# A change to a kernel

A Trainium2 kernel in raw Bass. Each change is traced through the code before it is run; then its result is given, and at the end why.

## The inputs

From the reference program:

~~~python
D_MODEL = 1024
BATCH = 1
SEQ = 256
DEPTH = 2
GRID_W = 64
ROPE_THETA = 10000.0
Q_BLOCK = 128
EPS = 1e-6
PLE_DIM = 256
MLA_HEADS = 8
MLA_Q_LORA = 256
MLA_KV_LORA = 128
MLA_NOPE = 64
MLA_ROPE = 32
MLA_V = 64
GLA_HEADS = 4
GLA_DK = 64
GLA_DV = 128
GLA_GATE_RANK = 16
GLA_GATE_NORM = 16.0
GLA_CHUNK = 64
GQA_HEADS = 16
GQA_KV_HEADS = 4
GQA_HEAD_DIM = 64
N_EXPERTS = 16
EC_CAPACITY_FACTOR = 2
EXPERT_FF = 1024
D_MIX = MLA_HEADS * MLA_V + GLA_HEADS * GLA_DV
EVEN_SPLITS = (MLA_Q_LORA, MLA_KV_LORA, MLA_ROPE,
               GLA_HEADS * GLA_DK, GLA_HEADS * GLA_DK, GLA_HEADS * GLA_DV,
               2 * GLA_GATE_RANK, GLA_HEADS * GLA_DV)
ODD_SPLITS = (GQA_HEADS * GQA_HEAD_DIM, GQA_KV_HEADS * GQA_HEAD_DIM, GQA_KV_HEADS * GQA_HEAD_DIM)
N_EVEN = (DEPTH + 1) // 2
N_ODD = DEPTH // 2
DEEPNORM_ALPHA = (2.0 * DEPTH) ** 0.25
DEEPNORM_BETA = (8.0 * DEPTH) ** -0.25
HEAD_DIM = 64
RET_HEADS = (3 * D_MODEL // 8) // HEAD_DIM
RET_CHUNK = 256
MOBA_TOPK = 3
def setup_inputs(seed=0):
    out = dict(first_inputs(seed))
    for name, value in second_inputs(seed + 1).items():
        if name != "x":
            out[name + "_2"] = value
    return out
def setup_inputs(seed=0):
    import zlib
    import numpy as np
    out = dict(_drawn_inputs(seed))
    spreads = {}
    factors = {'mla_q_norm': 8.0,
     'mla_kv_norm': 8.0,
     'gla_gate_w_fwd': 3.378,
     'gla_gate_b_fwd': 6.922,
     'gla_gate_w_bwd': 3.218,
     'gla_gate_b_bwd': 6.989,
     'gla_norm': 8.0,
     'gqa_q_norm': 8.0,
     'gqa_k_norm': 8.0,
     'ple_gate_b': 8.0,
     'ffn1_norm_2': 3.975,
     'conv_b_2': 2.946,
     'conv_ln_g_2': 28.35,
     'conv_ln_b_2': 26.001,
     'ffn2_norm_2': 5.069,
     'final_norm_2': 7.46,
     'mix_norm_2': 3.729}
    for name, (base, spread) in spreads.items():
        noise = np.random.default_rng([zlib.crc32(name.encode()), seed]).standard_normal(out[name].shape)
        drawn = base * np.exp(spread * noise) if base else spread * noise
        out[name] = __import__('jax').numpy.asarray(drawn.astype(out[name].dtype))
    for name, factor in factors.items():
        out[name] = (out[name] * factor).astype(out[name].dtype)
    return out
~~~

## The kernel

This version passes the check below. Parts that the changes do not touch are left out, as marked.

~~~python
import concourse.bass as bass
import concourse.mybir as mybir
import numpy as np
from concourse.alu_op_type import AluOpType as ALU
F32 = mybir.dt.float32
BF16 = mybir.dt.bfloat16
I32 = mybir.dt.int32
F32R = mybir.dt.float32r
ACT = mybir.ActivationFunctionType
AX = mybir.AxisListType.X
P = 128
SEQ = 256
TILES = SEQ // P
D = 1024
DC = D // P
# ... lines 16 to 37 left out
EXPERTS, FF, PLE_DIM = 16, 1024, 256
CAP = 2 * SEQ // EXPERTS
QUADS = 4
QW = FF // QUADS
# ... lines 42 to 46 left out
F_GROUPS = D_FF // FG
# ... lines 48 to 79 left out
class Signal:
    def __init__(self, nc, name):
        self.sem = nc.alloc_semaphore(name)
        self.base = 0
    def at(self, n):
        return self.base + n
    def advance(self, n):
        self.base += n
class Chain:
    def __init__(self, nc, name):
        self.sem = nc.alloc_semaphore(name)
# ... lines 91 to 95 left out
class WeightStream:
    def __init__(self, nc, ring):
        self.ring = ring
        self.arrived = [nc.alloc_semaphore(f"weights_arrived_{s}") for s in range(WEIGHT_SLOTS)]
        self.used = nc.alloc_semaphore("weights_used")
# ... lines 101 to 103 left out
    def add(self, loads, index, n_loads=1):
# ... lines 105 to 116 left out
    def issue(self, sp):
        for u in range(self.issued, min(self.taken + WEIGHT_SLOTS, len(self.units))):
            if u >= WEIGHT_SLOTS:
                sp.wait_ge(self.used, u - WEIGHT_SLOTS + 1)
# ... lines 121 to 126 left out
def plan_weights(nc, stream, t):
    def matrix(w, n, leading=0):
        widths = [min(BANK, n - n0) for n0 in range(0, n, BANK)]
        for i, width in enumerate(widths):
# ... lines 131 to 135 left out
            stream.add(loads, n0)
# ... lines 137 to 143 left out
    def experts(layer):
# ... lines 145 to 156 left out
        for e in range(EXPERTS):
            for part in parts:
                stream.add(part, e)
    def ffn(which, layer):
        wg, wu, wd = (t[f"ffn{which}_{k}_2"] for k in ("wg", "wu", "wd"))
        def up(slot, f0):
            halves = slot.rearrange("p (h c f) -> p h c f", h=2, c=DC)
            return [(halves[:, h], w[layer, :, bass.ds(f0, FG)].rearrange("(c p) f -> p c f", p=P))
                    for h, w in enumerate((wg, wu))]
# ... lines 166 to 168 left out
        for i in range(F_GROUPS):
            stream.add(up, i * FG, 2)
            stream.add(down, i * FG)
    for layer in range(DEPTH):
        if layer % 2 == 0:
            matrix(t["w_in_even"][0], EVEN_IN)
            stream.add(up_projections, 0, 2)
# ... lines 176 to 179 left out
        stream.add(ple_projection, layer)
        experts(layer)
    for layer in range(DEPTH):
        ffn(1, layer)
        matrix(t["w_in_2"][layer], IN_2, 2 * CONV_W)
        matrix(t["w_out_2"][layer], D)
        ffn(2, layer)
def build_program(nc, t, out):
    address = {}
    def sb(name, *dims, dtype=F32):
        made = nc.alloc_sbuf_tensor(name, [P, *dims], dtype)
        address[name] = nc.sbuf_base - int(np.prod(dims)) * (2 if dtype == BF16 else 4)
        return made
    ring = sb("weight_ring", WEIGHT_SLOTS, SLOT)
# ... lines 194 to 199 stand in the diff
    rope_mla = sb("rope_mla", TILES, 2, ROPE_A // 2)
    rope_gqa = sb("rope_gqa", TILES, 2, HD // 2)
    causal, group_mean = chunk_masks[:, 0, :], chunk_masks[:, 1, :]
    zeros_bf = sb("zeros_bf", BANK, dtype=BF16)
    half_power = sb("half_power", 32)
    norm_cols = sb("norm_cols", DC)
    routers = sb("routers", DEPTH, DC, EXPERTS)
    stat = sb("stat", 128)
    arena_size = 18552
    arena = sb("arena", arena_size)
    def over(name, below, word, *dims):
# ... lines 211 to 217 stand in the diff
                                   for i, part in enumerate(("hi", "lo")))
                             for name, at in (("w", PARTS_AT), ("gate_w", 0)))
    ONE_HOT_AT, REST_AT, ROUTER_AT, SQUARES_AT = 12544, 8192, 15712, 14336
    rows_hi, rows_lo = over("rows_hi", "x_cols", 0, TILES, D), over("rows_lo", "arena", REST_AT, TILES, D)
    router_hi, router_lo = (over(f"router_{part}", "arena", ROUTER_AT + i * DC * EXPERTS, DC, EXPERTS)
                            for i, part in enumerate(("hi", "lo")))
    one_hot = over("one_hot", "arena", ONE_HOT_AT, TILES, EXPERTS * CAP)
    up_hi, up_lo = over("up_hi", "arena", 0, 2, 2, DC, P), over("up_lo", "arena", 4096, 2, 2, DC, P)
    down_hi, down_lo = over("down_hi", "arena", 8192, 2, D), over("down_lo", "arena", 10240, 2, D)
    hid_hi, hid_lo = over("hid_hi", "arena", 12288, 2, SEQ), over("hid_lo", "arena", 12800, 2, SEQ)
    ps = nc.alloc_psum_tensor("psum", [P, 8, BANK], F32)
    signals = {}
    def signal(name):
        if name not in signals:
            signals[name] = Signal(nc, name)
        return signals[name]
    dve_chain, act_chain, pool_chain = (Chain(nc, n) for n in ("dve_chain", "act_chain", "pool_chain"))
    stream = WeightStream(nc, ring)
    plan_weights(nc, stream, t)
    params = signal("params_loaded")
    setup_loaded = signal("setup_loaded")
    routers_loaded = signal("routers_loaded")
    params_count = [0]
    class Arena:
        def __init__(self, at=0):
            self.at = at
        def take(self, *dims):
            n = int(np.prod(dims))
            assert self.at + n <= arena_size, (self.at, n)
# ... lines 247 to 284 left out
    def column_steps(src, high, low, gain=None, root_diag=None, roots_ready=None, rows_ready=None):
# ... lines 286 to 288 left out
        def turn(pe):
            setup_ready(pe)
            if roots_ready is not None:
# ... lines 292 to 299 left out
            for a in range(TILES):
                if rows_ready is not None:
# ... lines 302 to 306 left out
        def keep_high(act):
            if gain is not None:
                act.wait_ge(gains_loaded.sem, gains_loaded.at(16))
            for b in range(DC // 2):
                act.wait_ge(turned.sem, turned.at(b + 1))
                if gain is None:
# ... lines 313 to 318 left out
        def keep_low(dve):
            for b in range(DC // 2):
# ... lines 321 to 323 left out
                if gain is None:
# ... lines 325 to 332 left out
    def close_columns():
        signal("columns_turned").advance(DC // 2), signal("columns_high_kept").advance(DC // 2)
        columns_made.advance(DC // 2)
    def columns_ready(engine, banks=DC // 2):
        engine.wait_ge(columns_made.sem, columns_made.at(banks - DC // 2))
    def to_columns(block, src, high, low, first_high, load, first_low=None, rows_ready=None, cast_first=False):
# ... lines 339 to 353 left out
        def _(dve):
            keep_low(dve)
            if first_low is not None:
                first_low(dve)
        close_columns()
    class PartedProducts:
        def __init__(self, first, n, x_high, x_low, banks, parts=w_parts, freed=None,
                     x_made=None):
            self.first, self.n, self.x_high, self.x_low, self.banks, self.freed = first, n, x_high, x_low, banks, freed
# ... lines 363 to 369 left out
        def raw(self, i, half):
            n = DC // 2 * self.width(i)
            return stream.slot(self.first + i)[:, half * n:(half + 1) * n]
        def part_high(self, act, i, half):
            k = 2 * i + half
            if half == 0:
                stream.wait(act, self.first + i)
# ... lines 377 to 380 left out
        def part_low(self, dve, i, half):
            src = self.raw(i, half)
            dve.wait_ge(self.high.sem, self.high.at(2 * i + half + 1))
            dve.tensor_tensor(self.w_lo[:, half, 0:src.shape[-1]], src, self.w_hi[:, half, 0:src.shape[-1]].bitcast(F32),
                              ALU.subtract).then_inc(self.low.sem if half == 0 else stream.used, 1)
        def first_high(self, act):
            self.part_high(act, 0, 0), self.part_high(act, 0, 1)
        def products(self, pe, i, only=None):
            width = self.width(i)
            for half in (range(2) if only is None else (only,)):
                high, low = (w[:, half, 0:DC // 2 * width].rearrange("p (c n) -> p c n", c=DC // 2) for w in
                             (self.w_hi, self.w_lo))
                for w_part, x_parts in ((high, (self.x_high, self.x_low)), (low, (self.x_high,))):
                    if w_part is high:
                        pe.wait_ge(self.high.sem, self.high.at(2 * i + half + 1))
                        if i == 0 and self.x_made is not None:
                            pe.wait_ge(self.x_made.sem, self.x_made.at(half + 1))
                        elif i == 0:
                            columns_ready(pe, DC // 4 * (half + 1))
                    elif half == 0:
                        pe.wait_ge(self.low.sem, self.low.at(i + 1))
                    else:
                        pe.wait_ge(stream.used, self.first + i + 1)
                    for a in range(TILES):
                        k = TILES * i + a
                        if self.freed is not None and half == 0 and w_part is high and k >= len(self.banks):
                            pe.wait_ge(self.freed.sem, self.freed.at(k - len(self.banks) + 1))
                        for c in range(DC // 2):
                            cc = half * DC // 2 + c
                            for x_part in x_parts:
                                last = pe.matmul(ps[:, self.banks[k % len(self.banks)], 0:width],
                                                 x_part[:, cc, a * P:(a + 1) * P], w_part[:, c, :],
                                                 start=cc == 0 and w_part is high and x_part is self.x_high,
                                                 stop=cc == DC - 1 and w_part is low)
# ... lines 415 to 417 left out
        def close(self):
            self.high.advance(2 * self.units), self.low.advance(self.units), self.done.advance(2 * self.units)
    def projection(n, banks=(4, 5, 6, 7, 0, 1, 2, 3)):
        return PartedProducts(stream.taken, n, x_hi, x_lo, banks, freed=signal("projection_kept"))
    def project(block, job, dst, leading=0, extra=None, activated=None, more_loads=None):
# ... lines 423 to 427 left out
        def _(sp):
            stream.issue(sp)
            if more_loads is not None:
# ... lines 431 to 437 left out
        def _(act):
            def keep(i):
                job.wait(act, i)
                n0 = i * BANK - leading if i * BANK >= leading else n - leading + i * BANK
                for a in range(TILES):
                    bank = ps[:, banks[(TILES * i + a) % len(banks)], 0:job.width(i)]
                    split, function = activated.get(n0, (0, None))
                    if function is None:
# ... lines 446 to 467 left out
        freed.advance(units * TILES)
    def inverse_root(pool, dst, sums, count):
        n = dst.shape[-1]
        pool_chain.link(pool, pool.tensor_scalar(dst, sums, 1.0 / count, EPS, ALU.mult, ALU.add))
        return pool.tensor_tensor(dst, dst, half_power[:, 0:n], ALU.pow)
    def rotate(engine, first, second, cos, sin, scratch, chain=dve_chain):
        fs, sc, fc, ss = scratch
        engine.tensor_tensor(fc, first, cos, ALU.mult)
        engine.tensor_tensor(ss, second, sin, ALU.mult)
        engine.tensor_tensor(fs, first, sin, ALU.mult)
        chain.link(engine, engine.tensor_tensor(sc, second, cos, ALU.mult))
        engine.tensor_tensor(first, fc, ss, ALU.subtract)
        return engine.tensor_tensor(second, fs, sc, ALU.add)
    def norm_stats(dve, y, stats, h, a):
        return dve.bn_stats(stats[:, a, 6 * h:6 * h + 6], y[:, a, h * BANK:(h + 1) * BANK])
    def layer_norm_steps(dve, y, stats, wanted, got, centred):
# ... lines 484 to 490 left out
        for a in range(TILES):
# ... lines 492 to 494 left out
            dve.tensor_tensor(x[:, a, :], y[:, a, :], ln_params[:, 1, :], ALU.add).then_inc(x_written.sem, 1)
    def tile_ready(engine, a):
        engine.wait_ge(x_written.sem, x_written.at(a + 1 - TILES))
    def layer_norm_root(pool, stats, wanted, got):
        pool.wait_ge(wanted.sem, wanted.at(1))
        root = stats[:, :, 14:15]
        pool_chain.link(pool, pool.tensor_scalar(root, stats[:, :, 13:14], 1.0, EPS, ALU.mult, ALU.add))
# ... lines 502 to 509 left out
    def mix_products(job):
# ... lines 511 to 513 left out
        def dve_side(dve):
            for k in range(4):
                if k < 2:
                    chunks = slice(4 * k, 4 * k + 4)
                    dve_chain.link(dve, dve.tensor_copy(x_hi[:, chunks, :], mix_cols[:, chunks, :]))
                    dve.tensor_tensor(mix_lo[:, chunks, :], mix_cols[:, chunks, :], x_hi[:, chunks, :].bitcast(F32),
# ... lines 520 to 522 left out
    def mix_out_norm(block):
        wanted, got, centred = (signal(s) for s in ("root_wanted", "root_ready", "tile_centred"))
        job = PartedProducts(stream.take(2), D, x_hi, mix_lo, range(4), x_made=signal("mix_parts_made"))
# ... lines 526 to 541 left out
        def _(dve):
            dve_side(dve)
            params_ready(dve)
            for h in range(2):
                job.wait(dve, h)
                cols = slice(h * BANK, (h + 1) * BANK)
                for a in range(TILES):
                    last = dve.scalar_tensor_tensor(out=y[:, a, cols], in0=x[:, a, cols], scalar=ALPHA,
                                                    in1=ps[:, 2 * h + a, :], op0=ALU.mult, op1=ALU.add)
# ... lines 551 to 559 left out
        job.x_made.advance(2), wanted.advance(1), got.advance(1), centred.advance(1)
        x_written.advance(TILES)
        return gate_job
    def attention(heads, q_of, k_of, v_of, mix_head, scale, masked, mem, beside=None):
# ... lines 564 to 575 left out
        with nc.Block() as block:
# ... lines 577 to 618 left out
            def _(dve):
                def peaks(h):
                    dve.wait_ge(scores.sem, scores.at(h + 1))
                    src = ps[:, h % deep, :].rearrange("p (a k) -> p a k", a=TILES)
                    if masked:
# ... lines 624 to 626 left out
                        for a in range(TILES):
                            last = dve.tensor_tensor(e_buf[:, h % deep, a, a * P:(a + 1) * P],
                                                     src[:, a, a * P:(a + 1) * P], causal, ALU.add)
                        dve_chain.link(dve, last)
                        for a in range(TILES):
                            last = dve.tensor_reduce(small[:, h % deep, a, 0:1], e_buf[:, h % deep, a, 0:keys(a)], AX,
# ... lines 633 to 653 left out
            def _(act):
# ... lines 655 to 674 left out
                def store(h):
                    act.wait_ge(summed.sem, summed.at(h + 1))
                    act.copy(mix_cols[:, (mix_head + h) // 2, :], ps[:, 6 + h // 2 % 2, 0:SEQ]).then_inc(stored.sem, 1)
# ... lines 678 to 706 left out
    def latent_attention(h):
# ... lines 708 to 733 left out
        with nc.Block() as block:
# ... lines 735 to 744 left out
            def _(act):
# ... lines 746 to 768 left out
                for a in range(TILES):
                    if a == 0:
                        act.wait_ge(ready.sem, ready.at(1))
                    else:
                        act.wait_ge(stream.used, unit + 1)
# ... lines 774 to 794 left out
            def _(pe):
# ... lines 796 to 817 left out
                for a in range(TILES):
# ... lines 819 to 827 left out
                    last.then_inc(ready.sem if a == 0 else stream.used, 1)
# ... lines 829 to 836 left out
            def _(dve):
# ... lines 838 to 851 left out
                dve.scalar_tensor_tensor(out=soft, in0=log_a, scalar=-2.0, in1=logits, op0=ALU.mult,
                                         op1=ALU.add).then_inc(logits_taken.sem, 1)
# ... lines 854 to 873 left out
    def gla(h, base, log_a, gain):
# ... lines 875 to 895 left out
        with nc.Block() as block:
# ... lines 897 to 900 left out
            def _(pe):
# ... lines 902 to 942 left out
                for a in range(TILES):
                    for hd in range(GLA_HEADS):
# ... lines 945 to 949 left out
                        for d in range(2):
                            pe.matmul(ps[:, bank, cols], att[:, 2 * d + hh, 2 * pr + a, :],
                                      h[:, a, O_GV + hd * DV:O_GV + (hd + 1) * DV], start=d == 0, stop=False,
                                      skip_group_check=True)
# ... lines 954 to 966 left out
            def _(act):
                act.activation(gate, h[:, :, O_GR:O_GR + GLA_HEADS * DV], ACT.Silu).then_inc(silus.sem, 1)
# ... lines 969 to 1085 left out
    def odd_mixer(block):
# ... lines 1087 to 1122 left out
        def sum_heads(dve, g):
            n = TILES * group_heads[g]
            dve.wait_ge(squared.sem, squared.at(g + 1))
            dve.tensor_reduce(stat_of(g, 0), squares[:, 0:n * HD].rearrange("p (h d) -> p h d", d=HD), AX,
                              ALU.add).then_inc(summed.sem, 1)
# ... lines 1128 to 1210 left out
    def experts(block, layer, job, next_high):
# ... lines 1212 to 1214 left out
        assert mem.at == REST_AT
# ... lines 1216 to 1218 left out
        silu_g = mem.take(QW)
        hidden = mem.take(QW)
# ... lines 1221 to 1223 left out
        assert loop_end == ONE_HOT_AT
# ... lines 1225 to 1235 left out
        assert mem.at == ROUTER_AT and ROUTER_AT + 2 * DC * EXPERTS <= GATE_LOW_AT
# ... lines 1237 to 1239 left out
        four_hot = [mix_cols[:, :, :].rearrange("p c q -> p (c q)"), Arena(GATE_LOW_AT).take(DC * SEQ)]
# ... lines 1241 to 1276 left out
        def _(pe):
            passes = ((router_hi, gate_hi), (router_hi, gate_lo), (router_lo, gate_hi))
            columns_ready(pe)
            pe.wait_ge(router_low_kept.sem, router_low_kept.at(1))
            for c in range(DC):
                for k, (w_part, x_part) in enumerate(passes):
                    last = pe.matmul(ps[0:EXPERTS, 0, 0:SEQ], w_part[:, c, :], x_part[:, c, :],
                                     start=c == 0 and k == 0, stop=c == DC - 1 and k == len(passes) - 1)
# ... lines 1285 to 1310 left out
            for c in range(DC):
                if c >= 4:
                    pe.wait_ge(kept.sem, kept.at(c - 3))
                for a in range(TILES):
                    for part in (rows_hi, rows_lo):
                        last = pe.matmul(ps[:, c % 4, :], part[:, a, bass.ds(c, P, DC)], one_hot[:, a, :],
                                         start=a == 0 and part is rows_hi,
                                         stop=a == TILES - 1 and part is rows_lo)
# ... lines 1319 to 1333 left out
            for h in range(2):
                for a in range(TILES):
# ... lines 1336 to 1339 left out
                    last.then_inc(stream.used if (h, a) == (1, 1) else ple_v.sem, 1)
# ... lines 1341 to 1363 left out
        def _(dve):
# ... lines 1365 to 1371 left out
            dve_chain.link(dve, dve.tensor_reduce(top, lg, AX, ALU.max))
            dve.tensor_tensor(aff, lg, wide(top), ALU.subtract).then_inc(maxed.sem, 1)
            dve.wait_ge(exped.sem, exped.at(1))
            dve_chain.link(dve, dve.tensor_reduce(total, aff, AX, ALU.add))
# ... lines 1376 to 1389 left out
            dve_chain.link(dve, dve.tensor_tensor_scan(rank[0:EXPERTS, :], ones[0:EXPERTS, :],
                                                       chosen[0:EXPERTS, :], 0.0, ALU.mult, ALU.add))
# ... lines 1392 to 1414 left out
            for h in range(2):
                for a in range(TILES):
                    cols = slice(h * BANK, (h + 1) * BANK)
                    dve.tensor_tensor(rest[:, a, cols], bias[:, cols], ps[:, 4 + 2 * h + a, :],
                                      ALU.add).then_inc(biased.sem, 1)
            for h in range(2):
                for a in range(TILES):
                    dve.wait_ge(ple_s.sem, ple_s.at(2 * h + a + 1))
                    if (h, a) == (1, 1):
                        dve.wait_ge(stream.used, ple_unit + 1)
# ... lines 1425 to 1432 left out
        for s in (logits, affs, turned, ranked, turned_back, hot, exped, ple_p, ple_pk, logit_rows, logit_kept,
                  router_high, router_low_kept):
            s.advance(1)
        job.close()
        rows_high.advance(1), maxed.advance(1), ones_made.advance(1), four.advance(2)
        biased.advance(4), ple_s.advance(4), ple_v.advance(3), ple_added.advance(1)
        gathered.advance(DC), kept.advance(DC), spread_s.advance(EXPERTS // 2), spread_kept.advance(EXPERTS // 2)
        first = stream.take(6 * EXPERTS)
        assert stream.issued == first + WEIGHT_SLOTS
        token_set, back_set, silued, hid, h_turned, h_kept, part_0, part_1 = (signal(s) for s in (
            "expert_tokens_set", "scatter_rows_set", "expert_gates_activated", "expert_hidden_ready",
            "expert_hidden_turned", "expert_hidden_kept", "partial_0_kept", "partial_1_kept"))
        used = stream.used
# ... lines 1446 to 1448 left out
        def _(sp):
            with sp.Fori(0, EXPERTS - 1) as e:
                for k in range(6):
                    sp.wait_ge(used, e * 6 + (first + k + 1))
                    stream.load(sp, first + k, e + 1)
            stream.issued = first + 6 * EXPERTS
            stream.issue(sp)
        @block.tensor
        def _(pe):
            pe.wait_ge(spread_kept.sem, spread_kept.at(0))
            for b in range(4):
                pe.matmul(ps[:, b, :], zeros_bf[:, 0:P], zeros_bf[:, :], start=True, stop=False,
                          skip_group_check=True)
            pe.wait_ge(ple_added.sem, ple_added.at(0))
            with pe.Fori(0, EXPERTS) as e:
                pe.wait_ge(token_set.sem, e + token_set.at(1))
                for k in range(4):
                    u = first + k
# ... lines 1467 to 1473 left out
                    last.then_inc(used, 1)
                pe.wait_ge(hid.sem, e + hid.at(1))
                for i in range(2):
                    last = pe.transpose(ps[:, 4, i * P:(i + 1) * P], hidden[:, bass.ds(i, P, 2)], ident[:, :])
                last.then_inc(h_turned.sem, 1)
                pe.wait_ge(h_kept.sem, e + h_kept.at(1))
                for k in range(2):
                    u = first + 4 + k
# ... lines 1482 to 1490 left out
                    last.then_inc(used, 1)
                pe.wait_ge(back_set.sem, e + back_set.at(1))
                for h, part in enumerate((part_0, part_1)):
                    pe.wait_ge(part.sem, e + part.at(1))
                    for a in range(TILES):
                        last = pe.matmul(ps[:, 2 * h + a, :], back_now[:, a * P:(a + 1) * P],
                                         partial[:, h * BANK:(h + 1) * BANK], start=False, stop=False,
                                         skip_group_check=True)
                    last.then_inc(scattered.sem, 1)
        @block.scalar
        def _(act):
            with act.Fori(0, EXPERTS) as e:
                act.wait_ge(used, e * 6 + (first + 2))
                act.activation(silu_g, ps[:, 4, 0:QW], ACT.Silu).then_inc(silued.sem, 1)
                act.wait_ge(h_turned.sem, e + h_turned.at(1))
                act.copy(hc, ps[:, 4, 0:2 * P].rearrange("p (i q) -> p i q", i=2)).then_inc(h_kept.sem, 1)
                act.wait_ge(used, e * 6 + (first + 6))
                act.copy(partial[:, 0:BANK], ps[:, 6, :]).then_inc(part_0.sem, 1)
        @block.vector
        def _(dve):
            dve.wait_ge(ple_added.sem, ple_added.at(0))
            for a in range(TILES):
                last = dve.scalar_tensor_tensor(out=rest[:, a, :], in0=x[:, a, :], scalar=ALPHA, in1=rest[:, a, :],
                                                op0=ALU.mult, op1=ALU.add)
            dve_chain.link(dve, last)
            with dve.Fori(0, EXPERTS) as e:
                dve.wait_ge(silued.sem, e + silued.at(1))
                dve.wait_ge(used, e * 6 + (first + 4))
                dve.tensor_tensor(hidden, silu_g, ps[:, 5, 0:QW], ALU.mult).then_inc(hid.sem, 1)
                dve.wait_ge(used, e * 6 + (first + 6))
                dve.tensor_copy(partial[:, BANK:], ps[:, 7, :]).then_inc(part_1.sem, 1)
        @block.gpsimd
        def _(pool):
            pool.wait_ge(kept.sem, kept.at(0))
            pool.wait_ge(spread_kept.sem, spread_kept.at(0))
            with pool.Fori(0, EXPERTS) as e:
                pool.wait_ge(used, e * 6 + (first - 2))
                pool.tensor_copy(tokens_now.rearrange("p c (u s) -> p c u s", u=1),
                                 picked_cols[:, :, bass.ds(e, 1), :]).then_inc(token_set.sem, 1)
                pool.wait_ge(used, e * 6 + (first + 1))
                pool.tensor_copy(back_now.rearrange("p (u q) -> p u q", u=1),
                                 spread_back[:, bass.ds(e, 1), :]).then_inc(back_set.sem, 1)
        for s in (token_set, back_set, silued, hid, h_turned, h_kept, part_0, part_1):
            s.advance(EXPERTS)
        scattered.advance(2 * EXPERTS)
# ... lines 1536 to 1538 left out
        def _(dve):
            params_ready(dve)
            for h in range(2):
                dve.wait_ge(scattered.sem, scattered.at(h + 1 - 2))
                for a in range(TILES):
                    cols = slice(h * BANK, (h + 1) * BANK)
                    last = dve.tensor_tensor(rest[:, a, cols], rest[:, a, cols], ps[:, 2 * h + a, :], ALU.add)
# ... lines 1546 to 1557 left out
        wanted.advance(1), got.advance(1), centred.advance(1)
        x_written.advance(TILES)
# ... lines 1560 to 1567 left out
    def rms_columns(block, gain_row, diag_at, more_high=None, more_params=()):
        root_diag = Arena(diag_at).take(TILES, P)
        rooted, spread_out = signal("root_ready"), signal("root_diagonals_ready")
        turn, keep_high, keep_low = column_steps(x, x_hi, x_lo, gain=norm_cols, root_diag=root_diag,
                                                 roots_ready=spread_out)
        @block.sync
        def _(sp):
            columns_ready(sp)
# ... lines 1576 to 1585 left out
        def _(act):
            sum_squares(act)
            keep_high(act)
            if more_high is not None:
# ... lines 1590 to 1600 left out
            inverse_root(pool, square_roots, square_sums, D).then_inc(rooted.sem, 1)
        rooted.advance(1), spread_out.advance(1), squared.advance(1), gains_loaded.advance(16)
        close_columns()
    def ffn_up_weights(unit):
        return stream.slot(unit).rearrange("p (h c f) -> p h c f", h=2, c=DC)
    def first_ffn_high(act):
        stream.wait(act, stream.taken)
        act.copy(up_hi[:, 0], ffn_up_weights(stream.taken)[:, :, :, 0:P]).then_inc(signal("up_high_kept").sem, 1)
    def ffn(block, gain_row, next_high):
        mem = Arena(13312)
        silu_g = mem.take(2, SEQ)
        hidden = mem.take(2, SEQ)
        steps_total = 2 * F_GROUPS
        first = stream.taken
        used = stream.used
# ... lines 1616 to 1621 stand in the diff
        def shifted(r, per_trip, value):
            return value if isinstance(r, int) else r * per_trip + value
        def up_weights(k):
            return ffn_up_weights(first + k // 2 * 2)[:, :, :, k % 2 * P:k % 2 * P + P]
        def down_weights(k):
            return stream.slot(first + k // 2 * 2 + 1)[:, k % 2 * D:(k % 2 + 1) * D]
        def arrived(engine, u, r):
            value = stream.value[u]
            step = stream.value[u + WEIGHT_SLOTS] - value if u + WEIGHT_SLOTS < first + 2 * F_GROUPS else 0
            engine.wait_ge(stream.arrived[u % WEIGHT_SLOTS], shifted(r, step, value))
        rms_columns(block, gain_row, arena_size - TILES * P)
        stream.take(2 * F_GROUPS)
        assert stream.issued == first + WEIGHT_SLOTS
        def all_steps(engine, step, last, before_loop=None):
            step(0, 0), step(1, 0)
            if before_loop is not None:
                before_loop()
            with engine.Fori(0, trips) as r:
                for k in range(2, 2 + body):
                    step(k, r)
            for k in range(2 + trips * body, last):
                step(k, 0)
        @block.sync
        def _(sp):
            def reload(u, r):
                sp.wait_ge(used, r * WEIGHT_SLOTS + (u - WEIGHT_SLOTS + 1))
# ... lines 1648 to 1650 left out
            with sp.Fori(0, loads) as r:
                for k in range(WEIGHT_SLOTS):
                    reload(first + WEIGHT_SLOTS + k, r)
            stream.issued = first + WEIGHT_SLOTS * (loads + 1)
            stream.issue(sp)
        @block.tensor
        def _(pe):
            def clear_sums():
                for b in range(4):
                    pe.matmul(ps[:, b, :], zeros_bf[:, 0:P], zeros_bf[:, :], start=True, stop=False,
                              skip_group_check=True)
            def down(k, r):
                f = k % 2
                if f == 0:
                    pe.wait_ge(lo_down.sem, shifted(r, body // 2, lo_down.at(k // 2 + 1)))
                else:
                    pe.wait_ge(used, shifted(r, body, first + k // 2 * 2 + 2))
                pe.wait_ge(made.sem, shifted(r, 3 * body, made.at(3 * k + 3)))
                for a in range(TILES):
                    rows = slice(a * P, (a + 1) * P)
                    for x_part, w_part in ((hid_hi, down_hi), (hid_hi, down_lo), (hid_lo, down_hi)):
                        for h in range(2):
                            last = pe.matmul(ps[:, 2 * h + a, :], x_part[:, f, rows],
                                             w_part[:, f, h * BANK:(h + 1) * BANK], start=False, stop=False,
                                             skip_group_check=True)
                last.then_inc(down_done.sem, 1)
            def up(k, r):
# ... lines 1678 to 1699 stand in the diff
                    down(k - 2, r)
                if k < steps_total:
                    up(k, r)
            all_steps(pe, step, steps_total + 2, clear_sums)
        @block.scalar
        def _(act):
            def high_up(k, r):
                if k % 2 == 0:
                    arrived(act, first + k // 2 * 2, r)
                if k >= 2:
                    act.wait_ge(up_done.sem, shifted(r, body, up_done.at(k - 1)))
                act.copy(up_hi[:, k % 2], up_weights(k)).then_inc(hi_up.sem, 1)
            def high_down(k, r):
                if k % 2 == 0:
                    arrived(act, first + k // 2 * 2 + 1, r)
                if k >= 2:
                    act.wait_ge(down_done.sem, shifted(r, body, down_done.at(k - 1)))
                act.copy(down_hi[:, k % 2], down_weights(k)).then_inc(hi_down.sem, 1)
            def step(k, r):
                if k >= 1:
                    high_down(k - 1, r)
# ... lines 1721 to 1730 stand in the diff
        @block.vector
        def _(dve):
            def low_up(k, r):
                dve.wait_ge(hi_up.sem, shifted(r, body, hi_up.at(k + 1)))
                dve.tensor_tensor(up_lo[:, k % 2], up_weights(k), up_hi[:, k % 2].bitcast(F32), ALU.subtract
                                  ).then_inc(lo_up.sem if k % 2 == 0 else used, 1)
            def low_down(k, r):
                dve.wait_ge(hi_down.sem, shifted(r, body, hi_down.at(k + 1)))
                dve.tensor_tensor(down_lo[:, k % 2], down_weights(k), down_hi[:, k % 2].bitcast(F32), ALU.subtract
# ... lines 1740 to 1748 stand in the diff
                dve.tensor_copy(hid_hi[:, f, :], hidden[:, f, :]).then_inc(made.sem, 1)
                dve.wait_ge(made.sem, shifted(r, 3 * body, made.at(3 * k + 2)))
                dve.tensor_tensor(hid_lo[:, f, :], hidden[:, f, :], hid_hi[:, f, :].bitcast(F32),
                                  ALU.subtract).then_inc(made.sem, 1)
            def step(k, r):
                if k >= 1:
                    low_down(k - 1, r)
                if k + 1 < steps_total:
                    low_up(k + 1, r)
                if k < steps_total:
                    hidden_parts(k, r)
            low_up(0, 0)
            all_steps(dve, step, steps_total + 1)
            dve.wait_ge(down_done.sem, down_done.at(steps_total))
            for a in range(TILES):
                for h in range(2):
                    cols = slice(h * BANK, (h + 1) * BANK)
                    last = dve.scalar_tensor_tensor(out=x[:, a, cols], in0=ps[:, 2 * h + a, :], scalar=0.5,
                                                    in1=x[:, a, cols], op0=ALU.mult, op1=ALU.add)
                last.then_inc(x_written.sem, 1)
        for s in (hi_up, hi_down, up_done, down_done, silued):
# ... lines 1770 to 1775 stand in the diff
        act.wait_ge(down_done.sem, down_done.at(2 * F_GROUPS))
        projection(IN_2, MIXER_BANKS).part_high(act, 0, 0)
    def second_mixer(block, layer):
        mem = Arena()
        z = mem.take(TILES, IN_2)
        conv_mem = Arena(mem.at)
        decay = mem.take(RET_HEADS, TILES, SEQ)
        acc = mem.take(2, SEQ)
        conv_norm = mem.take(2, 2)
        assert mem.at <= PARTS_AT
        conv_pad = conv_mem.take(2, KERNEL - 1 + SEQ)
        taps = conv_mem.take(CONV_W)
        tap_cols = conv_mem.take(2, KERNEL + 1)
        qk_cols = mem.take(4 * RW // P, SEQ)
        after = mem.at
# ... lines 1791 to 1794 left out
        assert mem.at <= arena_size - 2 * SEQ
# ... lines 1796 to 1830 left out
        def add_tap(dve, j):
            for c in range(2):
# ... lines 1833 to 1835 left out
                if j == 0:
                    last = dve.tensor_scalar(acc[:, c, :], window, tap_cols[:, c, 0:1],
                                             tap_cols[:, c, KERNEL:KERNEL + 1], ALU.mult, ALU.add)
                else:
                    last = dve.scalar_tensor_tensor(out=acc[:, c, :], in0=window, scalar=tap_cols[:, c, j:j + 1],
                                                    in1=acc[:, c, :], op0=ALU.mult, op1=ALU.add)
# ... lines 1842 to 1854 left out
        project(block, job, z, leading=2 * CONV_W, extra={"tensor": conv_on_tensor, "scalar": conv_on_scalar, "vector": conv_on_vector,
                   "gpsimd": conv_on_gpsimd},
            activated={o_ca: (CONV_W, ACT.Sigmoid), o_rg // BANK * BANK: (o_rg % BANK, ACT.Silu)})
        tapped.advance(2 * KERNEL)
        for s in (gated, conv_turned, conv_kept, padded):
            s.advance(1)
        def heads():
# ... lines 1862 to 1919 left out
            turned.advance(n_chunks // 2)
            for s in (rotated_ret, rotated_moba, means, centre_ready, sq, variances, rooted):
                s.advance(1)
# ... lines 1923 to 1933 left out
            class Retention:
                @staticmethod
                def tensor(pe, step):
# ... lines 1937 to 1960 left out
                    elif step is None:
# ... lines 1962 to 1968 left out
                def vector(dve, step):
# ... lines 1970 to 1983 left out
                    elif step == 1:
                        dve.wait_ge(outs_kept.sem, outs_kept.at(1))
                        dve.tensor_reduce(sums.rearrange("p (a h) -> p a h", a=TILES),
                                          squares.rearrange("p a (h d) -> p a h d", d=HD), AX,
                                          ALU.add).then_inc(summed.sem, 1)
# ... lines 1989 to 1997 left out
                def scalar(act, step):
                    if step == -1:
                        params_ready(act)
                        act.wait_ge(scaled.sem, scaled.at(1))
                        for c in range(2):
                            act.activation(mix_cols[:, 2 * rc + c, :], centred[:, c, :], ACT.Silu,
# ... lines 2004 to 2007 left out
                    elif step is None:
                        act.wait_ge(mixed.sem, mixed.at(1))
                        act.copy(mix_cols[:, 0:2, :], ps[:, 0, :].rearrange("p (c q) -> p c q", c=2))
                        act.copy(mix_cols[:, 2, :], ps[:, 1, 0:SEQ])
# ... lines 2012 to 2020 left out
            ret_scores.advance(RET_HEADS), decayed.advance(RET_HEADS), outs.advance(RET_HEADS)
            for s in (scaled, outs_kept, summed, rooted, normed, mixed):
                s.advance(1)
        return heads
    def mix_out(block):
        job = PartedProducts(stream.take(2), D, x_hi, mix_lo, range(4), x_made=signal("mix_parts_made"))
# ... lines 2027 to 2038 left out
        def _(dve):
            dve_side(dve)
            for h in range(2):
                job.wait(dve, h)
                for a in range(TILES):
                    cols = slice(h * BANK, (h + 1) * BANK)
                    last = dve.tensor_tensor(x[:, a, cols], x[:, a, cols], ps[:, 2 * h + a, :], ALU.add)
# ... lines 2046 to 2048 left out
        job.x_made.advance(2), x_written.advance(TILES)
# ... lines 2050 to 2121 left out
~~~

## The check

Each version is built for the chip and then run in the instruction-level simulator with its race detector on. The run must end, and the outputs must be finite and agree with the reference within bounds. A version can fail by a data race, a semaphore race, a deadlock, NaN or inf, wrong values, a read of memory that it has not written, or a refusal by the build. The simulator fills memory that was never written with NaN and refuses most reads of bytes that still belong to an earlier tile.

## Change 1, to the kernel above

~~~diff
--- before.py
+++ after.py
@@ -194,6 +194,7 @@
     x = sb("x", TILES, D)
     x_cols = sb("x_cols", DC, SEQ)
     mix_cols = sb("mix_cols", DC, SEQ)
+    assert address["mix_cols"] == address["x_cols"] + 4 * DC * SEQ
     ln_params = sb("ln_params", 2, D)
     ident = sb("ident", P)
     chunk_masks = sb("chunk_masks", 4, P)
@@ -211,7 +212,8 @@
         return nc.alloc_sbuf_tensor_at(name, [P, *dims], F32R, offset=address[below] + 4 * word)
     HALF = DC // 2 * BANK
     PARTS_AT, GATE_LOW_AT = (arena_size - 4 * HALF) // 8 * 8, (arena_size - DC * SEQ) // 8 * 8
-    x_hi, x_lo = over("x_hi", "x_cols", 0, DC, SEQ), over("x_lo", "mix_cols", 0, DC, SEQ)
+    x_both = over("x_both", "x_cols", 0, 2, DC, SEQ)
+    x_hi, x_lo = x_both[:, 0, :, :], x_both[:, 1, :, :]
     gate_parts = over("gate_hi", "mix_cols", 0, DC, SEQ), over("gate_lo", "arena", GATE_LOW_AT, DC, SEQ)
     mix_lo = over("mix_lo", "arena", 4096, DC, SEQ)
     w_parts, gate_w_parts = (tuple(over(f"{name}_{part}", "arena", at + i * 2 * HALF, 2, HALF)
@@ -1616,6 +1618,7 @@
         names = ("up_high_kept", "up_low_kept", "down_high_kept", "down_low_kept", "up_products_ready",
                  "down_products_done", "ffn_gates_activated", "hidden_parts_made")
         hi_up, lo_up, hi_down, lo_down, up_done, down_done, silued, made = (signal(n) for n in names)
+        joined = signal("gate_and_up_joined")
         body = WEIGHT_SLOTS
         trips = (steps_total - 4) // body
         assert trips * body == steps_total - 4
@@ -1678,22 +1681,25 @@
                 f = k % 2
                 pe.wait_ge(hi_up.sem, shifted(r, body, hi_up.at(k + 1)))
                 if k >= 2:
-                    pe.wait_ge(made.sem, shifted(r, 3 * body, made.at(3 * k - 5)))
-                for h in range(2):
-                    for w_part, x_parts in ((up_hi, (x_hi, x_lo)), (up_lo, (x_hi,))):
-                        if w_part is up_lo and h == 0:
-                            if f == 0:
-                                pe.wait_ge(lo_up.sem, shifted(r, body // 2, lo_up.at(k // 2 + 1)))
-                            else:
-                                pe.wait_ge(used, shifted(r, body, first + k // 2 * 2 + 1))
-                        for c in range(DC):
-                            if k == 0 and h == 0 and w_part is up_hi and c % 2 == 0:
-                                columns_ready(pe, c // 2 + 1)
-                            for x_part in x_parts:
-                                last = pe.matmul(ps[:, 4 + f, h * SEQ:(h + 1) * SEQ], w_part[:, f, h, c, :],
-                                                 x_part[:, c, :],
-                                                 start=c == 0 and w_part is up_hi and x_part is x_hi,
-                                                 stop=c == DC - 1 and w_part is up_lo)
+                    pe.wait_ge(joined.sem, shifted(r, 2 * body, joined.at(2 * k - 2)))
+                passes = [(h, w_part) for h in range(2) for w_part in (up_hi, up_lo)]
+                if k == 0:
+                    passes.sort(key=lambda one: one[1] is up_lo)
+                for h, w_part in passes:
+                    if w_part is up_lo and h == 0:
+                        if f == 0:
+                            pe.wait_ge(lo_up.sem, shifted(r, body // 2, lo_up.at(k // 2 + 1)))
+                        else:
+                            pe.wait_ge(used, shifted(r, body, first + k // 2 * 2 + 1))
+                    for c in range(DC):
+                        if k == 0 and h == 0 and w_part is up_hi and c % 2 == 0:
+                            columns_ready(pe, c // 2 + 1)
+                        if w_part is up_hi:
+                            last = pe.matmul(ps[:, 4 + 2 * f + h, :], w_part[:, f, h, c, :], x_both[:, :, c, :],
+                                             start=c == 0, stop=False, skip_group_check=True)
+                        else:
+                            last = pe.matmul(ps[:, 4 + 2 * f + h, 0:SEQ], w_part[:, f, h, c, :], x_hi[:, c, :],
+                                             start=False, stop=c == DC - 1, skip_group_check=True)
                 last.then_inc(up_done.sem, 1)
             def step(k, r):
                 if k >= 2:
@@ -1721,10 +1727,8 @@
                 if k + 1 < steps_total:
                     high_up(k + 1, r)
                 if k < steps_total:
-                    act.wait_ge(up_done.sem, shifted(r, body, up_done.at(k + 1)))
-                    if k >= 2:
-                        act.wait_ge(made.sem, shifted(r, 3 * body, made.at(3 * k - 5)))
-                    act.activation(silu_g[:, k % 2, :], ps[:, 4 + k % 2, 0:SEQ], ACT.Silu).then_inc(silued.sem, 1)
+                    act.wait_ge(joined.sem, shifted(r, 2 * body, joined.at(2 * k + 1)))
+                    act.activation(silu_g[:, k % 2, :], silu_g[:, k % 2, :], ACT.Silu).then_inc(silued.sem, 1)
             all_steps(act, step, steps_total + 1)
             if next_high is not None:
                 next_high(act)
@@ -1740,9 +1744,13 @@
                                   ).then_inc(lo_down.sem if k % 2 == 0 else used, 1)
             def hidden_parts(k, r):
                 f = k % 2
+                dve.wait_ge(up_done.sem, shifted(r, body, up_done.at(k + 1)))
+                for h, joint in enumerate((silu_g, hidden)):
+                    dve.tensor_reduce(joint[:, f, :], ps[:, 4 + 2 * f + h, :].rearrange("p (t q) -> p q t", t=2), AX,
+                                      ALU.add).then_inc(joined.sem, 1)
+                dve.wait_ge(joined.sem, shifted(r, 2 * body, joined.at(2 * k + 2)))
                 dve.wait_ge(silued.sem, shifted(r, body, silued.at(k + 1)))
-                dve.tensor_tensor(hidden[:, f, :], silu_g[:, f, :], ps[:, 4 + f, SEQ:2 * SEQ],
-                                  ALU.mult).then_inc(made.sem, 1)
+                dve.tensor_tensor(hidden[:, f, :], silu_g[:, f, :], hidden[:, f, :], ALU.mult).then_inc(made.sem, 1)
                 if k >= 2:
                     dve.wait_ge(down_done.sem, shifted(r, body, down_done.at(k - 1)))
                 dve.wait_ge(made.sem, shifted(r, 3 * body, made.at(3 * k + 1)))
@@ -1770,6 +1778,7 @@
             s.advance(steps_total)
         x_written.advance(TILES)
         lo_up.advance(F_GROUPS), lo_down.advance(F_GROUPS), made.advance(3 * steps_total)
+        joined.advance(2 * steps_total)
     MIXER_BANKS = (4, 5, 0, 1, 2, 3)
     def first_mixer_high(act):
         down_done = signal("down_products_done")
~~~

### Trace

**1. The diff, hunk by hunk.**
- Setup: an assert that `mix_cols` starts 8192 bytes after `x_cols`.
- Views: `x_both` spans `[P, 2, DC, SEQ]` from `x_cols`; `x_hi` and `x_lo` become slices of it.
- `ffn`: new signal `joined`.
- `up`: the wait on `made` becomes a wait on `joined`. The banks go from `4 + f` to `4 + 2 * f + h`. The high pass streams 512 columns, the low pass writes `0:SEQ`, and step 0 is reordered.
- Scalar: waits `joined`, then applies Silu in place on `silu_g`. Its `up_done` and `made` waits go.
- Vector: waits `up_done`, does two `tensor_reduce` from PSUM into `silu_g` and `hidden`, waits `joined` and `silued`, then multiplies in SBUF.
- End: `joined.advance(2 * steps_total)`.

**2. Do the views keep their bytes?** `x_cols` is 8 × 256 × 4 = 8192 bytes per partition, and `mix_cols` is the very next `sb` call. The size needs no padding to a 32-byte multiple, so the assert should hold. Slice 0 then covers the old `x_hi` bytes and slice 1 the old `x_lo` bytes. Shapes stay `[P, 8, 256]` and the dtype stays F32R. Printed uses index them (`x_hi[:, chunks, :]`, `x_part[:, cc, ...]`) and compare object identity (`x_part is self.x_high`), where the same object is stored and compared. No SBUF is added. Uses inside the omitted part of `column_steps` cannot be seen.

**3. Is the new matmul legal?** `w_part[:, f, h, c, :]` is 128 × 128. `x_both[:, :, c, :]` is `[128, 2, 256]` with steps 2048 and 1, 512 moving elements in all. The output `ps[:, 4 + 2 * f + h, :]` is 512 fp32, which is 2048 bytes, exactly one bank. The Trainium skill gives 128×512 as the moving limit for every dtype, and one bank as the output limit. Partitions come from dim 0 only. The output is two-dimensional and the moving operand three-dimensional; element counts agree. Whether the builder wants equal ranks is not shown, and that stays a residual risk.

**4. Accumulation bits.** For h=0, f=0: c=0 has `start=True` on all 512 columns of bank 4, then c=1..7 accumulate. The low pass then adds to columns 0:256 with `start=False`. Those bits are set by the high pass, so it adds. Could h=1 clear h=0's bits, given the step 0 order (0,hi), (1,hi), (0,lo), (1,lo)? h=1 uses bank 5, and the Trainium skill's PSUM page limits the clearing to the bank being written. Both groups can be open together. Columns 256:512 never get `stop=True`; `skip_group_check=True` is on every one of these, as on the banks 0-3 sums, which also never stop.

**5. Values.** Columns 0:256 hold hi·hi + lo·hi, and 256:512 hold w_hi·x_lo. The view `"p (t q) -> p q t"` with t=2 reduces over t and leaves `[P, 256]`, the old three-term sum. h=0 lands in `silu_g` (gate, as `halves[:, 0]` is `wg`) and h=1 in `hidden` (up). Only one input is in PSUM, which VectorE may read. Their product after Silu is the old result.

**6. Reads of x at step 0.** At h=0, high pass, c=0,2,4,6 wait `columns_ready` 1,2,3,4. Each bank of columns holds two chunks, and `columns_made` follows the low part, which itself is taken against the high part. So both halves of `x_both[:, :, c, :]` exist. (1,hi) follows after all four waits. (0,lo) waits `lo_up.at(1)`, raised by `low_up(0, 0)` before the vector steps. (1,lo) needs the same tensor write. k=1 waits `used` at `first + 1`, as before.

**7. Are banks 5, 6 and 7 free?** Suppose the column turns use 4-7: bank 5 is first written after `columns_ready(4)`, and banks 6 and 7 later still, so both readers of the turned banks are done. If the turns use 0-3 there is no overlap. Bank 4's first write stands after the same wait as before. `clear_sums` and `down` stay in 0-3. In `experts`, banks 6 and 7 are read into `partial`; the scatter waits `part_0` and `part_1`, then the norm writes x, which the turns read. Attention's copies from banks 6 and 7 feed `mix_cols`, and so the parts and x. Both are ordered before `ffn`.

**8. Bank reuse, by numbers.** Let B be `body`.
- k=0: banks 4,5, no wait. k=1: banks 6,7.
- k=2: banks 4,5 wait `joined.at(2)`, both reduces of step 0.
- k=3: banks 6,7 wait `at(4)`.
- Trip r, step k: `r*2B + 2k - 2`, which is both reduces of global step rB+k-2.
- Last up, k=steps_total-1: `at(2*steps_total - 4)`, step steps_total-3, same parity.

All increments come from VectorE in order. While the reduces read step k's banks, the tensor engine writes at most step k+1's other pair, so there is no bank collision. ScalarE no longer reads these banks.

**9. SBUF hazards on `silu_g` and `hidden`.** ScalarE lost `made.at(3k-5)`, which kept Silu from overwriting `silu_g[f]` before the step k-2 multiply. What replaces it? ScalarE waits `joined.at(2k+1)`, raised by a reduce that stands after VectorE's own wait `made.at(3(k-2)+1)`, which proves that multiply done. The reduce itself overwrites `silu_g` after the same wait. For `hidden[f]`, the earlier reader is `hid_lo` of k-2, increment 3(k-2)+3 = 3k-3. Step k-1 waits `made.at(3k-2)`, past it, before step k begins. The multiply reads `hidden`, written by the second reduce: it waits `joined.at(2k+2)`. It reads Silu's output: `silued.at(k+1)`. The in-place read and write have equal patterns. First reads are covered too, since the reduces write all 256 columns.

**10. The removed `up_done` wait on ScalarE.** `high_up(k)` still waits `up_done.at(k-1)` directly. A following `first_ffn_high` overwriting `up_hi[:, 0]` needs the last even up finished; ScalarE's last `joined` wait follows VectorE's `up_done.at(steps_total)`, so the order carries through.

**11. Cycle?** Tensor up(k) needs high_up(k) (scalar step k-1), low_up(k) (vector step k-1, before its reduces) and joined from step k-2. Vector step k needs up(k), silued k and, for `hid_hi`, down(k-2), which precedes up(k) on the tensor queue. Scalar's Silu k needs vector's first reduce, which does not need Silu. At k=0: high_up(0) came early, low_up(0), up(0), reduces, Silu, multiply. At the tail, k=steps_total only does `low_down`, and tensor finishes the last two downs. Nothing turns back on itself.

**12. After the loops.** The total is two per step, matched by `advance(2 * steps_total)`, so the next `ffn` starts with a right base. `w_hi` of the next projection covers words 10360 to 14456, across `silu_g` and `hidden` (13312 to 14336). Its copy waits `down_done.at(2 * F_GROUPS)`, and the last down follows every `made`. The mixer's banks 4 and 5 are rewritten only after that. One more semaphore is taken; the full count is not printed.

**13. Weighing.** No hazard was found open. The riskiest new access is VectorE's reduce into `silu_g`, which ScalarE transforms in place; `joined.at(2 * k + 1)` and `silued.at(k + 1)` close it on both sides. Bank reuse is closed by `joined.at(2 * k - 2)`. What remains is a builder objection to the operand ranks or to an unseen use of the slices. A pass is the forecast.

Verdict before the run: it passes the check (chance of passing: 85 in 100).

### Result

The version passed the check. It also gave the right result on a Trainium2 chip.

## Why change 1 passed

A near version read memory that it had not written, or went out of bounds:

~~~text
RuntimeError: Attempt to read data for sbuf tensor x_both_63 (id: 35) accessed memory that's potentially conflicting with
  - x_hi_49 (line 212, 
~~~

From that version to this one:

~~~diff
--- before.py
+++ after.py
@@ -213,5 +213,6 @@
     HALF = DC // 2 * BANK
     PARTS_AT, GATE_LOW_AT = (arena_size - 4 * HALF) // 8 * 8, (arena_size - DC * SEQ) // 8 * 8
-    x_hi, x_lo = over("x_hi", "x_cols", 0, DC, SEQ), over("x_lo", "mix_cols", 0, DC, SEQ)
+    x_both = over("x_both", "x_cols", 0, 2, DC, SEQ)
+    x_hi, x_lo = x_both[:, 0, :, :], x_both[:, 1, :, :]
     gate_parts = over("gate_hi", "mix_cols", 0, DC, SEQ), over("gate_lo", "arena", GATE_LOW_AT, DC, SEQ)
     mix_lo = over("mix_lo", "arena", 4096, DC, SEQ)
@@ -224,5 +225,4 @@
                             for i, part in enumerate(("hi", "lo")))
     one_hot = over("one_hot", "arena", ONE_HOT_AT, TILES, EXPERTS * CAP)
-    x_both = over("x_both", "x_cols", 0, 2, DC, SEQ)
     up_hi, up_lo = over("up_hi", "arena", 0, 2, 2, DC, P), over("up_lo", "arena", 4096, 2, 2, DC, P)
     down_hi, down_lo = over("down_hi", "arena", 8192, 2, D), over("down_lo", "arena", 10240, 2, D)
~~~

The place that could most easily have broken is the new moving operand `x_both[:, :, c, :]`. It reads in one instruction the high and low parts that `rms_columns` makes through `x_hi` and `x_lo`.

In the near version those two were separate `over(...)` tensors, and `x_both` was a third one laid on the same bytes. Its message names `x_both_63` as the tensor read and `x_hi_49` as the conflicting one. The bytes had been written under another tensor, so the checker counted them as not belonging to `x_both`.

Here `x_hi, x_lo = x_both[:, 0, :, :], x_both[:, 1, :, :]`, so writer and reader share one tensor. The assert `address["mix_cols"] == address["x_cols"] + 4 * DC * SEQ` keeps slice 1 on the old `x_lo` bytes. The rule about names comes from the message, not from a skill page. What the near version would do on a chip was not run; its addresses are the same.

The rest holds by waits: bank pairs 4,5 and 6,7 are reused after `joined.at(2 * k - 2)`, and Silu starts after `joined.at(2 * k + 1)`. The 512-column pass fills exactly one bank, and `start=True` at c=0 clears only that bank's bits, as the Trainium skill's PSUM page states.

The trace in hindsight. The forecast was right. Steps 8 and 9 decided it, with sound counts: `joined.at(2)` at k=2, `2*steps_total - 4` at the last up, and 3k-3 below 3k-2 for `hidden`. 

Step 2 established that `x_hi` and `x_lo` are slices of `x_both`, but only compared bytes and shapes. It did not ask under which tensor the bytes are written and read, which is what separates this version from the near one. Step 13 therefore named a different access as the riskiest.

Step 7 rested on left-out lines for the banks of the column turns ("Suppose"), and step 2 left unseen uses in `column_steps` open. The result settles step 3's doubt about operand ranks and step 12's about the semaphore count.

To carry over. When a change reads two neighbouring buffers as one operand, check that the writers use slices of that same tensor, since the simulator refused bytes written under an overlapping one, and that the two regions really adjoin.
